# A change to a kernel

A Trainium2 kernel in Tile for eight cores. Each change is traced through the code before it is run; then its result is given, and at the end why.

## The inputs

From the reference program:

~~~python
D_MODEL = 1024
BATCH = 1
SEQ = 1024
DEPTH = 1
PLE_DIM = 256
D_RNN = 1280
RNN_BLOCKS = 10
RNN_BLOCK_W = D_RNN // RNN_BLOCKS
CONV_W = 4
LRU_C = 8.0
HEAD_DIM = 128
HEADS_PER_GROUP = 4
ATTN_PATTERNS = ((128, 1), (512, 4), (2048, 16))
N_GROUPS = len(ATTN_PATTERNS)
ATT_W = HEADS_PER_GROUP * HEAD_DIM
QKV_W = N_GROUPS * 3 * ATT_W
N_BRANCH = 2
N_IN = 2 * D_RNN + QKV_W + ATT_W + N_BRANCH * D_MODEL
ROPE_THETA = 10000.0
EPS = 1e-6
OFF_Z_RNN = D_RNN
OFF_QKV = 2 * D_RNN
OFF_Z_ATT = OFF_QKV + QKV_W
OFF_GATES = OFF_Z_ATT + ATT_W
kernel_name = "hybrid_rglru_dilated_attn_block"
_drawn_inputs = setup_float32
def setup_float32(seed: int = 0) -> dict:
    key = jax.random.key(0)
    ks = jax.random.split(key, 24)
    f32 = jnp.float32
    def nrm(k, shape, scale):
        return jax.random.normal(k, shape, f32) * scale
    u = jax.random.uniform(ks[9], (DEPTH, D_RNN), f32, minval=0.9, maxval=0.999)
    return {
        "x": nrm(ks[0], (BATCH, SEQ, D_MODEL), 1.0),
        "p": nrm(ks[1], (DEPTH, BATCH, SEQ, PLE_DIM), 1.0),
        "norm_mix": 1.0 + nrm(ks[2], (DEPTH, D_MODEL), 0.02),
        "w_in": nrm(ks[3], (DEPTH, D_MODEL, N_IN), D_MODEL ** -0.5),
        "b_in": nrm(ks[4], (DEPTH, N_IN), 0.01),
        "conv_w": nrm(ks[5], (DEPTH, CONV_W, D_RNN), CONV_W ** -0.5),
        "conv_b": nrm(ks[6], (DEPTH, D_RNN), 0.01),
        "w_rg_a": nrm(ks[7], (DEPTH, RNN_BLOCKS, RNN_BLOCK_W, RNN_BLOCK_W), RNN_BLOCK_W ** -0.5),
        "b_rg_a": nrm(ks[8], (DEPTH, D_RNN), 0.01),
        "w_rg_x": nrm(ks[10], (DEPTH, RNN_BLOCKS, RNN_BLOCK_W, RNN_BLOCK_W), RNN_BLOCK_W ** -0.5),
        "b_rg_x": nrm(ks[11], (DEPTH, D_RNN), 0.01),
        "lru_lambda": jnp.log(u) - jnp.log1p(-u),
        "q_norm": 1.0 + nrm(ks[12], (DEPTH, N_GROUPS, HEAD_DIM), 0.02),
        "k_norm": 1.0 + nrm(ks[13], (DEPTH, N_GROUPS, HEAD_DIM), 0.02),
        "w_o_rnn": nrm(ks[14], (DEPTH, D_RNN, D_MODEL), D_RNN ** -0.5),
        "w_o_att": nrm(ks[15], (DEPTH, ATT_W, D_MODEL), ATT_W ** -0.5),
        "w_out": nrm(ks[16], (DEPTH, D_MODEL, D_MODEL), D_MODEL ** -0.5),
        "norm_ple": 1.0 + nrm(ks[17], (DEPTH, D_MODEL), 0.02),
        "w_ple_gate": nrm(ks[18], (DEPTH, D_MODEL, D_MODEL), D_MODEL ** -0.5),
        "b_ple_gate": nrm(ks[19], (DEPTH, D_MODEL), 0.01),
        "w_ple": nrm(ks[20], (DEPTH, PLE_DIM, D_MODEL), PLE_DIM ** -0.5),
    }
def setup_float32(seed=0):
    import zlib
    import numpy as np
    out = dict(_drawn_inputs(seed))
    spreads = {}
    factors = {'norm_mix': 8.0,
     'b_in': 8.0,
     'conv_b': 24.238,
     'b_rg_a': 64.0,
     'b_rg_x': 64.0,
     'q_norm': 8.0,
     'k_norm': 8.0,
     'norm_ple': 64.0,
     'b_ple_gate': 64.0,
     'p': 3.089,
     'w_ple_gate': 4.625,
     'w_ple': 3.092}
    for name, (base, spread) in spreads.items():
        noise = np.random.default_rng([zlib.crc32(name.encode()), seed]).standard_normal(out[name].shape)
        drawn = base * np.exp(spread * noise) if base else spread * noise
        out[name] = __import__('jax').numpy.asarray(drawn.astype(out[name].dtype))
    for name, factor in factors.items():
        out[name] = (out[name] * factor).astype(out[name].dtype)
    return out
def setup_inputs():
    return {k: jnp.asarray(v).astype(jnp.bfloat16) for k, v in setup_float32(0).items()}
~~~

## The kernel

This version passes the check below.

~~~python
import numpy as np
import ml_dtypes
from concourse import mybir, bass
BF = mybir.dt.bfloat16
FH = mybir.dt.float16
F32 = mybir.dt.float32
ALU = mybir.AluOpType
ACTF = mybir.ActivationFunctionType
AX = mybir.AxisListType
GROUP = [list(range(8))]
OFF_QKV = 2560
OFF_ZA = OFF_QKV + 4608
OFF_G = OFF_ZA + 512
NEG = -1e30
SCALE = 128.0 ** -0.5
EPS = 1e-6
def input_shard_spec():
    return {"p": (None, None, ("core_a", "core_b", "hbm"), None)}
def _tables():
    bf = ml_dtypes.bfloat16
    pos = np.arange(1024, dtype=np.float64)
    inv = 10000.0 ** (-np.arange(0, 128, 2, dtype=np.float64) / 128)
    ang = pos[None, :] * inv[:, None]
    cs = np.zeros((2, 128, 2, 1024), np.float16)
    for s in range(2):
        order = np.concatenate([np.arange(s, 1024, 2), np.arange(1 - s, 1024, 2)])
        c, sn = np.cos(ang)[:, order], np.sin(ang)[:, order]
        cs[s, :, 0] = np.concatenate([c, c], 0)
        cs[s, :, 1] = np.concatenate([sn, sn], 0)
    mk = np.zeros((2, 128, 2048), np.float32)
    i = np.arange(128)[:, None]
    for s in range(2):
        for rho in range(2):
            c = np.arange(384)[None, :]
            uq = 2 * i + rho
            uk = c - 128
            own = (uk <= uq) & (uk >= uq - 64)
            if s == 0:
                oth = (uk <= uq - 1) & (uk >= uq - 64)
            else:
                oth = (uk <= uq) & (uk >= uq - 63)
            mk[s, :, rho * 768:rho * 768 + 384] = np.where(own, 0, NEG)
            mk[s, :, rho * 768 + 384:rho * 768 + 768] = np.roll(np.where(oth, 0, NEG), -128, axis=1)
        j = np.arange(128)[None, :]
        mk[s, :, 1536:1664] = np.where(j >= i, 0, NEG)
        mk[s, :, 1664:1792] = np.where(j <= i, 0, NEG)
        same = (i - j) % 4 == 0
        mk[s, :, 1792:1920] = np.where(same, 0, NEG)
        mk[s, :, 1920:2048] = np.where(same & (j <= i), 0, NEG)
    mk = mk.astype(bf)
    sel = np.zeros((8, 128, 2, 64), np.float32)
    for c in range(8):
        h = c // 2
        A = [c, 8, 9, 10 + c, 18, 19]
        A += [20 + g * 12 + j * 4 + h for g in range(3) for j in range(3)]
        A += [56 + h, 60 + c, 68 + c]
        A += [76 + k * 10 + c for k in range(4)]
        A += [76 + k * 10 + 8 + e for k in range(4) for e in range(2)]
        for col, r in enumerate(A):
            sel[c, r, 0, col] = 1
        Bc = []
        for base in (0, 10, 20, 30):
            Bc += [base + c, base + 8, base + 9]
        Bc += list(range(40, 62))
        for col, r in enumerate(Bc):
            sel[c, r, 1, 30 + col] = 1
    sel = sel.astype(bf)
    cc = np.zeros((8, 128, 20), np.float32)
    for c in range(8):
        cc[c, :, 0] = 0.0 if c == 0 else 1.0
        cc[c, :, 1] = 0.5 if c == 0 else 0.0
        for e in range(8):
            cc[c, :, 2 + e] = 1.0 if e < c else 0.0
            cc[c, :, 10 + e] = 0.0 if e < c else 1.0
    idt = np.zeros((128, 3, 128), np.float32)
    idt[:, 0] = np.eye(128)
    for o in range(64):
        idt[o + 64, 1, o] = -1.0
        idt[o, 1, o + 64] = 1.0
    idt[:, 2] = 1.0
    return cs, mk, sel, cc, idt.astype(np.float16)
def kernel(tc, ins, outs):
    with tc.manual_schedule(engines={mybir.EngineType.Activation, mybir.EngineType.PE}):
        _body(tc, ins, outs)
def _body(tc, ins, outs):
    nc = tc.nc
    cs_np, mk_np, sel_np, cc_np, idt_np = _tables()
    cs_d = nc.inline_tensor(cs_np, name="rope_tab")
    mk_d = nc.inline_tensor(mk_np, name="mask_tab")
    sel_d = nc.inline_tensor(sel_np, name="sel_tab")
    cc_d = nc.inline_tensor(cc_np, name="core_tab")
    idt_d = nc.inline_tensor(idt_np, name="ident_tab")
    pid = nc.partition_id()
    s = pid % 2
    so = 1 - s
    hh = pid // 2
    x = ins["x"][0]
    w_in = ins["w_in"][0].rearrange("(k p) n -> p k n", p=128)
    act, dve, pe, pool = nc.scalar, nc.vector, nc.tensor, nc.gpsimd
    def table(i):
        act.add_instruction(mybir.InstLoadActFuncSet(name=nc.get_next_instruction_name(), act_func_set_id=i, ins=[], outs=[]))
    EXP_TANH, LN_EXP = 0, 6
    with tc.tile_pool(name="main", bufs=1) as P, \
            tc.tile_pool(name="psum", bufs=6, space=bass.MemoryType.PSUM) as PS, \
            tc.tile_pool(name="psum2", bufs=2, space=bass.MemoryType.PSUM) as PS2:
        def wt(name, shape=(128, 1024), dt=BF):
            return P.tile(list(shape), dt, name=name, tag="w2k", bufs=28)
        def bank(dt=F32):
            return PS.tile([128, 512 if dt == F32 else 1024], dt, name="bank", tag="bank")
        idt = P.tile([128, 2, 128], FH, name="idt")
        act.dma_start(out=idt[:], in_=idt_d[:, 0:2, :])
        ident, perm = idt[:, 0], idt[:, 1]
        nm8 = P.tile([8, 128], BF, name="nm8")
        act.dma_start(out=nm8[:], in_=ins["norm_mix"][0].rearrange("(r c) -> r c", c=128))
        onesb = P.tile([128, 128], BF, name="onesb")
        pool.memset(onesb[:], 1.0)
        pA = P.tile([128, 128], BF, name="pA")
        pB = P.tile([128, 128], BF, name="pB")
        pool.memset(pA[:], 0.0)
        pool.memset(pB[:], 0.0)
        epsb = P.tile([128, 2], F32, name="epsb")
        pool.memset(epsb[:, 0:1], EPS)
        pool.memset(epsb[:, 1:2], 1e-18)
        pool.dma_start(out=pB[54:62, :], in_=ins["norm_ple"][0].rearrange("(r c) -> r c", c=128))
        sel = P.tile([128, 2, 64], BF, name="sel")
        act.dma_start(out=sel[:], in_=sel_d[bass.ds(pid, 1)].rearrange("o p a b -> p (o a) b"))
        table(LN_EXP)
        xs = []
        xr_d = x.rearrange("(u two) d -> two u d", two=2)
        def wcols(name, col):
            t = wt(name)
            nc.sync.dma_start(out=t[:].rearrange("p (k n) -> p k n", k=8), in_=w_in[:, :, bass.ds(col, 128)])
            return t[:].rearrange("p (k n) -> p k n", k=8)
        def wqkv(g, j):
            return wcols(f"w_{g}_{j}", OFF_QKV + g * 1536 + j * 512 + hh * 128)
        W = {}
        def load_x(t):
            xt = wt(f"x{t}")
            src = xr_d[bass.ds(s if t < 4 else so, 1), 128 * (t % 4):128 * (t % 4) + 128, :]
            nc.sync.dma_start(out=xt[:], in_=src.rearrange("o u d -> u (o d)"))
            xs.append(xt)
        for t in range(4):
            load_x(t)
        w_xm = wcols("w_xm", pid * 128)
        W[0, 1] = wqkv(0, 1)
        for t in range(4, 8):
            load_x(t)
        act.dma_start(out=pA[0:76, :], in_=ins["b_in"][0].rearrange("(r c) -> r c", c=128))
        act.dma_start(out=pA[76:116, :], in_=ins["conv_w"][0].rearrange("k (r c) -> (k r) c", c=128))
        for nm, o, n in (("conv_b", 0, 10), ("b_rg_a", 10, 10), ("b_rg_x", 20, 10), ("lru_lambda", 30, 10)):
            pool.dma_start(out=pB[o:o + n, :], in_=ins[nm][0].rearrange("(r c) -> r c", c=128))
        pool.dma_start(out=pB[40:43, :], in_=ins["q_norm"][0])
        pool.dma_start(out=pB[43:46, :], in_=ins["k_norm"][0])
        cc = P.tile([128, 20], F32, name="cc")
        act.dma_start(out=cc[:], in_=cc_d[bass.ds(pid, 1)].rearrange("o p a -> p (o a)"))
        W[0, 0] = wqkv(0, 0)
        cs = P.tile([128, 2, 1024], FH, name="cs")
        nc.sync.dma_start(out=cs[:], in_=cs_d[bass.ds(s, 1)].rearrange("o p a b -> p (o a) b"))
        W[0, 2] = wqkv(0, 2)
        rg = P.tile([128, 3, 2, 128], BF, name="rg")
        for j, nm in enumerate(("w_rg_a", "w_rg_x")):
            nc.sync.dma_start(out=rg[:, 0, j, :], in_=ins[nm][0][bass.ds(pid, 1)].rearrange("o i j -> i (o j)"))
            nc.sync.dma_start(out=rg[:, 1:3, j, :], in_=ins[nm][0][8:10].rearrange("o i j -> i o j"))
        w_xe = P.tile([128, 8, 256], BF, name="w_xe")
        nc.sync.dma_start(out=w_xe[:], in_=w_in[:, :, 1024:1280])
        bv = P.tile([1, 3, 128], BF, name="bv")
        b_in = ins["b_in"][0]
        nc.sync.dma_start(
            out=bv[:],
            in_=b_in[OFF_QKV:OFF_QKV + 4608].rearrange("(o g j n) -> o g j n", o=1, g=3, j=3)[:, :, 2, bass.ds(hh * 128, 128)])
        for g, j in ((1, 1), (1, 0), (1, 2), (2, 1), (2, 0), (2, 2)):
            W[g, j] = wqkv(g, j)
        w_za = wcols("w_za", OFF_ZA + hh * 128)
        mk = P.tile([128, 2048], BF, name="mk")
        nc.sync.dma_start(out=mk[:], in_=mk_d[bass.ds(s, 1)].rearrange("o p a -> p (o a)"))
        w_zm = wcols("w_zm", 1280 + pid * 128)
        w_ze = P.tile([128, 8, 256], BF, name="w_ze")
        nc.sync.dma_start(out=w_ze[:], in_=w_in[:, :, 2304:2560])
        w_g = [wcols(f"w_g{j}", OFF_G + 1024 * j + pid * 128) for j in range(2)]
        def t1k(name, dt=FH):
            return P.tile([128, 512], dt, name=name, tag="t_" + name, bufs=2)
        def r4(name):
            return P.tile([128, 1024], F32, name=name, tag="r4", bufs=5)
        def r2(name):
            return P.tile([128, 1028], FH, name=name, tag="r2", bufs=7)
        nmx = P.tile([128, 8], F32, name="nmx")
        pc = P.tile([128, 64], F32, name="pc")
        ph = P.tile([128, 64], F32, name="ph")
        hnT = P.tile([128, 8, 1026], FH, name="hnT", tag="hnT")
        dve.memset(hnT[:, :, 0:2], 0.0)
        ssq = P.tile([128, 8], F32, name="ssq")
        rst = P.tile([128, 8], F32, name="rst")
        xns = {}
        def norm_pair(t0):
            for t in (t0, t0 + 1):
                junk = P.tile([128, 2560], FH, name="junk", tag="S", bufs=2)
                if t % 2 == 0:
                    act.activation(junk[:, 0:1024], xs[t][:], ACTF.Square, accum_out=ssq[:, t:t + 1])
                else:
                    dve.scalar_tensor_tensor(out=junk[:, 0:1024], in0=xs[t][:], scalar=1.0, in1=xs[t][:],
                                             op0=ALU.mult, op1=ALU.mult, accum_out=ssq[:, t:t + 1])
            act.activation(rst[:, t0:t0 + 2], ssq[:, t0:t0 + 2], ACTF.Ln, scale=1.0 / 1024, bias=epsb[:, 0:1])
            act.activation(rst[:, t0:t0 + 2], rst[:, t0:t0 + 2], ACTF.Exp, scale=-0.5)
            for t in (t0, t0 + 1):
                xn = P.tile([128, 1024], FH, name="xn", tag="w2k", bufs=28)
                dve.tensor_scalar(out=xn[:], in0=xs[t][:], scalar1=rst[:, t:t + 1], scalar2=None, op0=ALU.mult)
                xns[t] = xn
        def transposes(half):
            for k in range(8):
                ps = bank(FH)
                for t in range(4):
                    pe.transpose(ps[:, 128 * t:128 * t + 128], xns[4 * half + t][:, 128 * k:128 * k + 128], ident)
                dst = hnT[:, k, 2 + 512 * half:2 + 512 * half + 512]
                if k % 2 == 0:
                    dve.tensor_scalar(out=dst, in0=ps[:, 0:512], scalar1=nmx[:, k:k + 1], scalar2=None, op0=ALU.mult)
                else:
                    act.activation(dst, ps[:, 0:512], ACTF.Copy, scale=nmx[:, k:k + 1])
        own = [hnT[:, k, 2:514] for k in range(8)]
        oth = [hnT[:, k, 514:1026] for k in range(8)]
        def proj(w, rhs, n=512):
            ps = bank()
            for k in range(8):
                pe.matmul(ps[:, 0:n], lhsT=w[:, k, :], rhs=rhs[k], start=(k == 0), stop=(k == 7))
            return ps
        warm = PS2.tile([128, 512], F32, name="po", tag="po")
        for i in range(48):
            pe.matmul(warm[:, 0:128], lhsT=onesb[:], rhs=onesb[:], start=True, stop=True)
        ident8 = P.tile([8, 8], BF, name="ident8")
        dve.tensor_copy(out=ident8[:], in_=ident[0:8, 0:8])
        ps = bank(BF)
        pe.transpose(ps[:, 0:8], nm8[:], ident8[:])
        norm_pair(0)
        dve.tensor_copy(out=nmx[:], in_=ps[:, 0:8])
        norm_pair(2)
        transposes(0)
        ps = bank()
        pe.matmul(ps[:, 0:64], lhsT=pA[:], rhs=sel[:, 0, :], start=True, stop=False)
        pe.matmul(ps[:, 0:64], lhsT=pB[:], rhs=sel[:, 1, :], start=False, stop=True)
        dve.tensor_copy(out=pc[:], in_=ps[:, 0:64])
        dve.tensor_scalar(out=ph[:], in0=pc[:], scalar1=0.5, scalar2=None, op0=ALU.mult)
        xr = r2("xr")
        dve.memset(xr[:, 0:3], 0.0)
        def x_main(off, rhs):
            ps = proj(w_xm, rhs)
            act.activation(xr[:, bass.ds(off + 3, 512, 2)], ps[:], ACTF.Identity, bias=pc[:, 0:1])
        Kt = {0: P.tile([128, 1024], FH, name="K0"), 1: P.tile([128, 512], FH, name="K1"), 2: P.tile([128, 512], FH, name="K2")}
        Qt = [P.tile([128, 512], FH, name=f"Q{g}") for g in range(3)]
        rqs = P.tile([128, 12], F32, name="rqs")
        pg = P.tile([128, 6, 128], FH, name="pg")
        for g in range(3):
            for j in range(2):
                pool.tensor_scalar(out=pg[:, 3 * j + g], in0=perm, scalar1=pc[:, 42 + 3 * j + g:43 + 3 * j + g], scalar2=None, op0=ALU.mult)
        class QK:
            def __init__(self, g, j, half):
                self.g, self.j, self.half = g, j, half
                c = 3 * g + j
                ps = proj(W[g, j], own if half == 0 else oth)
                self.raw = raw = t1k("raw")
                self.sq = sq = t1k("sq", BF)
                act.activation(raw[:], ps[:], ACTF.Identity, bias=pc[:, 6 + c:7 + c])
                pool.tensor_tensor(out=sq[:], in0=raw[:], in1=raw[:], op=ALU.mult)
            def rot(self):
                g, j, half, raw, sq = self.g, self.j, self.half, self.raw, self.sq
                gain = pc[:, 42 + 3 * j + g:43 + 3 * j + g]
                pr = bank()
                pe.matmul(pr[:], lhsT=pg[:, 3 * j + g], rhs=raw[:], start=True, stop=True)
                cos, sin = cs[:, 0, 512 * half:512 * half + 512], cs[:, 1, 512 * half:512 * half + 512]
                ta, tb = t1k("ta"), t1k("tb")
                dve.scalar_tensor_tensor(out=ta[:], in0=raw[:], scalar=gain, in1=cos, op0=ALU.mult, op1=ALU.mult)
                dve.tensor_tensor(out=tb[:], in0=pr[:], in1=sin, op=ALU.mult)
                pq = self.pq = bank()
                if j == 1:
                    pe.matmul(pq[:], lhsT=onesb[:], rhs=sq[:], start=True, stop=True)
                    dve.tensor_tensor(out=ta[:], in0=ta[:], in1=tb[:], op=ALU.add)
                    self.ta = ta
                else:
                    for b in range(2):
                        for rho in range(2):
                            i = 2 * b + rho
                            pe.matmul(pq[:, i:i + 1], lhsT=sq[:, 256 * b + rho:256 * b + 256:2], rhs=onesb[:, 0:1], start=True, stop=True)
                    dve.tensor_tensor(out=Qt[g][:], in0=ta[:], in1=tb[:], op=ALU.add)
            def norm(self):
                g, half, pq = self.g, self.half, self.pq
                if self.j == 1:
                    lk = t1k("lk", F32)
                    rk = t1k("rk")
                    act.activation(lk[:], pq[:], ACTF.Ln, scale=1.0 / 128, bias=epsb[:, 0:1])
                    act.activation(rk[:], lk[:], ACTF.Exp, scale=-0.5)
                    dve.tensor_tensor(out=Kt[g][:, 512 * half:512 * half + 512], in0=self.ta[:], in1=rk[:], op=ALU.mult)
                else:
                    act.activation(rqs[:, 4 * g:4 * g + 4], pq[:, 0:4], ACTF.Ln, scale=1.0 / 128, bias=epsb[:, 0:1])
                    act.activation(rqs[:, 4 * g:4 * g + 4], rqs[:, 4 * g:4 * g + 4], ACTF.Exp, scale=-0.5)
        V0 = P.tile([128, 8, 128], FH, name="V0")
        vb = P.tile([128, 3, 128], BF, name="vb")
        def v_bias():
            ps = bank()
            pe.matmul(ps[:, 0:384], lhsT=onesb[0:1, :], rhs=bv[0:1].rearrange("o g n -> o (g n)"), start=True, stop=True)
            dve.tensor_copy(out=vb[:].rearrange("p g n -> p (g n)"), in_=ps[:, 0:384])
        def v0(half):
            ps = bank()
            for t in range(4):
                o = 2 + 512 * half + 128 * t
                for k in range(8):
                    pe.matmul(ps[:, 128 * t:128 * t + 128], lhsT=hnT[:, k, o:o + 128], rhs=W[0, 2][:, k, :], start=(k == 0), stop=(k == 7))
            dve.tensor_tensor(out=V0[:, 4 * half:4 * half + 4, :], in0=ps[:].rearrange("p (t n) -> p t n", t=4),
                              in1=vb[:, 0:1].to_broadcast([128, 4, 128]), op=ALU.add)
        V12 = P.tile([128, 2, 2, 2, 128], FH, name="V12")
        def v12(g):
            ps = bank()
            for nb in range(2):
                for rho in range(2):
                    o = 2 + 256 * nb + rho
                    i = 2 * nb + rho
                    for k in range(8):
                        pe.matmul(ps[:, 128 * i:128 * i + 128], lhsT=hnT[:, k, o:o + 255:2], rhs=W[g, 2][:, k, :], start=(k == 0), stop=(k == 7))
            dve.tensor_tensor(out=V12[:, g - 1].rearrange("p a b n -> p (a b) n"), in0=ps[:].rearrange("p (t n) -> p t n", t=4),
                              in1=vb[:, g:g + 1].to_broadcast([128, 4, 128]), op=ALU.add)
        def silu(ps, n, col, zb, T):
            act.activation(zb, ps[:, 0:n], ACTF.Identity, scale=0.5, bias=ph[:, col:col + 1])
            act.activation(T, ps[:, 0:n], ACTF.Tanh, scale=0.5, bias=ph[:, col:col + 1])
        norm_pair(4)
        norm_pair(6)
        x_main(s, own)
        k0a = QK(0, 1, 0)
        q0 = QK(0, 0, 0)
        k0a.rot()
        transposes(1)
        q0.rot()
        k0a.norm()
        q0.norm()
        x_main(so, oth)
        hno = P.tile([128, 8, 132], FH, name="hno")
        pool.tensor_copy(out=hno[:, :, bass.ds(s, 66, 2)], in_=hnT[:, :, bass.ds(pid * 64, 66)])
        pool.tensor_copy(out=hno[:, :, bass.ds(so, 66, 2)], in_=hnT[:, :, bass.ds(pid * 64 + 512, 66)])
        xc = r2("xc")
        ca = r4("ca")
        cb = r4("cb")
        dve.tensor_scalar(out=ca[:], in0=xr[:, 0:1024], scalar1=pc[:, 18:19], scalar2=pc[:, 30:31], op0=ALU.mult, op1=ALU.add)
        dve.scalar_tensor_tensor(out=cb[:], in0=xr[:, 1:1025], scalar=pc[:, 19:20], in1=ca[:], op0=ALU.mult, op1=ALU.add)
        dve.scalar_tensor_tensor(out=ca[:], in0=xr[:, 2:1026], scalar=pc[:, 20:21], in1=cb[:], op0=ALU.mult, op1=ALU.add)
        dve.scalar_tensor_tensor(out=xc[:, 0:1024], in0=xr[:, 3:1027], scalar=pc[:, 21:22], in1=ca[:], op0=ALU.mult, op1=ALU.add)
        v_bias()
        v0(0)
        k0b = QK(0, 1, 1)
        v0(1)
        k0b.rot()
        k0b.norm()
        xre = P.tile([128, 2, 132], FH, name="xre")
        for e in range(2):
            ps = proj(w_xe[:, :, 128 * e:128 * e + 128], [hno[:, k, :] for k in range(8)], 132)
            act.activation(xre[:, e, :], ps[:, 0:132], ACTF.Identity, bias=pc[:, 1 + e:2 + e])
        dve.tensor_scalar(out=xre[:, :, 0:4], in0=xre[:, :, 0:4], scalar1=cc[:, 0:1], scalar2=None, op0=ALU.mult)
        lam = pc[:, 39:42]
        sp = P.tile([128, 4, 3], F32, name="sp")
        act.activation(sp[:, 0], lam, ACTF.Abs)
        act.activation(sp[:, 1], sp[:, 0], ACTF.Exp, scale=-1.0)
        act.activation(sp[:, 2], sp[:, 1], ACTF.Ln, bias=1.0)
        dve.tensor_scalar(out=sp[:, 3], in0=lam, scalar1=-1.0, scalar2=0.0, op0=ALU.mult, op1=ALU.max)
        lsc = P.tile([128, 3, 3], F32, name="lsc")
        dve.tensor_tensor(out=lsc[:, 1], in0=sp[:, 2], in1=sp[:, 3], op=ALU.add)
        dve.tensor_scalar(out=lsc[:, 0], in0=lsc[:, 1], scalar1=-4.0, scalar2=None, op0=ALU.mult)
        dve.tensor_scalar(out=lsc[:, 1], in0=lsc[:, 1], scalar1=4.0, scalar2=None, op0=ALU.mult)
        xce = P.tile([128, 2, 128], FH, name="xce")
        ce = P.tile([128, 10, 128], F32, name="ce", tag="S", bufs=2)[:, 0:4].rearrange("p (a e) t -> p a e t", a=2)
        for e in range(2):
            w = lambda k: pc[:, 22 + 2 * k + e:23 + 2 * k + e]
            dve.tensor_scalar(out=ce[:, 0, e], in0=xre[:, e, 1:129], scalar1=w(0), scalar2=pc[:, 31 + e:32 + e], op0=ALU.mult, op1=ALU.add)
            dve.scalar_tensor_tensor(out=ce[:, 1, e], in0=xre[:, e, 2:130], scalar=w(1), in1=ce[:, 0, e], op0=ALU.mult, op1=ALU.add)
            dve.scalar_tensor_tensor(out=ce[:, 0, e], in0=xre[:, e, 3:131], scalar=w(2), in1=ce[:, 1, e], op0=ALU.mult, op1=ALU.add)
            dve.scalar_tensor_tensor(out=xce[:, e], in0=xre[:, e, 4:132], scalar=w(3), in1=ce[:, 0, e], op0=ALU.mult, op1=ALU.add)
        table(EXP_TANH)
        Tr = r4("Tr")
        Ti = r2("Ti")
        Tre = P.tile([128, 2, 128], F32, name="Tre")
        Tie = P.tile([128, 2, 128], FH, name="Tie")
        trs = P.tile([128, 2], F32, name="trs")
        rps = {}
        for n in range(2):
            for j in range(2):
                rps[n, j] = bank()
                pe.matmul(rps[n, j][:], lhsT=rg[:, 0, j, :], rhs=xc[:, 512 * n:512 * n + 512], start=True, stop=True)
            act.activation(Tr[:, 512 * n:512 * n + 512], rps[n, 0][:], ACTF.Tanh, scale=0.5, bias=ph[:, 33:34])
            act.activation(Ti[:, 512 * n:512 * n + 512], rps[n, 1][:], ACTF.Tanh, scale=0.5, bias=ph[:, 36:37])
        k1 = QK(1, 1, 0)
        th = r4("th")
        a = r4("a")
        a2 = r4("a2")
        act.activation(a[:], Tr[:], ACTF.Exp, scale=lsc[:, 0, 0:1], bias=lsc[:, 0, 0:1])
        act.activation(th[:], Tr[:], ACTF.Tanh, scale=lsc[:, 1, 0:1], bias=lsc[:, 1, 0:1])
        pool.tensor_tensor(out=a2[:], in0=a[:], in1=a[:], op=ALU.mult)
        for j in range(2):
            ps = bank()
            for e in range(2):
                pe.matmul(ps[:, 128 * e:128 * e + 128], lhsT=rg[:, 1 + e, j, :], rhs=xce[:, e, :], start=True, stop=True)
            for e in range(2):
                src = ps[:, 128 * e:128 * e + 128]
                b = ph[:, 34 + 3 * j + e:35 + 3 * j + e]
                act.activation(Tre[:, e] if j == 0 else Tie[:, e], src, ACTF.Tanh, scale=0.5, bias=b)
        v12(1)
        k1.rot()
        the = P.tile([128, 2, 128], F32, name="the")
        ae = P.tile([128, 2, 128], F32, name="ae")
        a2e = P.tile([128, 2, 128], F32, name="a2e")
        car = P.tile([128, 4], F32, name="car")
        for e in range(2):
            dve.tensor_scalar(out=Tre[:, e], in0=Tre[:, e], scalar1=1.0, scalar2=lsc[:, 1, 1 + e:2 + e], op0=ALU.add, op1=ALU.mult)
        dve.tensor_reduce(out=trs[:], in_=Tre[:], axis=AX.X, op=ALU.add)
        act.activation(ae[:], Tre[:], ACTF.Exp, scale=-1.0)
        act.activation(the[:], Tre[:], ACTF.Tanh)
        act.activation(car[:, 0:2], trs[:], ACTF.Exp, scale=-1.0)
        dve.tensor_tensor(out=a2e[:], in0=ae[:], in1=ae[:], op=ALU.mult)
        dve.scalar_tensor_tensor(out=a2e[:], in0=a2e[:], scalar=1.0, in1=the[:], op0=ALU.add, op1=ALU.mult)
        dve.scalar_tensor_tensor(out=a2[:], in0=a2[:], scalar=1.0, in1=th[:], op0=ALU.add, op1=ALU.mult)
        q1 = QK(1, 0, 0)
        k2 = QK(2, 1, 0)
        q1.rot()
        table(LN_EXP)
        mu = r2("mu")
        mue = P.tile([128, 2, 128], FH, name="mue")
        act.activation(a2e[:], a2e[:], ACTF.Ln, scale=0.25, bias=epsb[:, 1:2])
        act.activation(mue[:], a2e[:], ACTF.Exp, scale=0.5)
        act.activation(a2[:], a2[:], ACTF.Ln, scale=0.25, bias=epsb[:, 1:2])
        act.activation(mu[:, 0:1024], a2[:], ACTF.Exp, scale=0.5)
        dve.memset(mu[:, 0:1], 0.5)
        dve.tensor_scalar(out=mue[:, :, 0:1], in0=mue[:, :, 0:1], scalar1=cc[:, 0:1], scalar2=cc[:, 1:2], op0=ALU.mult, op1=ALU.add)
        v = r2("v")
        ve = P.tile([128, 2, 128], FH, name="ve")
        dve.scalar_tensor_tensor(out=ve[:], in0=Tie[:], scalar=1.0, in1=xce[:], op0=ALU.add, op1=ALU.mult)
        dve.scalar_tensor_tensor(out=v[:, 0:1024], in0=Ti[:, 0:1024], scalar=1.0, in1=xc[:, 0:1024], op0=ALU.add, op1=ALU.mult)
        dve.tensor_tensor(out=ve[:], in0=ve[:], in1=mue[:], op=ALU.mult)
        dve.tensor_tensor(out=v[:, 0:1024], in0=v[:, 0:1024], in1=mu[:, 0:1024], op=ALU.mult)
        he = P.tile([128, 2, 128], F32, name="he")
        for e in range(2):
            dve.tensor_tensor_scan(out=he[:, e], data0=ae[:, e], data1=ve[:, e], initial=0.0, op0=ALU.mult, op1=ALU.add)
        dve.tensor_copy(out=car[:, 2:4], in_=he[:, :, 127])
        cg = P.tile([128, 8, 4], F32, name="cg")
        with tc.collective(replica_groups=GROUP, shared_outs=[cg[:]], sems=1) as c1:
            inc = c1.remote_dma_broadcast_einops(cg[:], car[:], remote_sem=c1.sems[0], repeat="R p c -> S p R c")
            c1.wait_inc(c1.sems[0], inc, acquire=[cg[:]])
        k1.norm()
        q1.norm()
        v12(2)
        k2.rot()
        q2 = QK(2, 0, 0)
        k2.norm()
        ps_za = proj(w_za, own)
        q2.rot()
        q2.norm()
        hm = r2("hm")
        dve.tensor_tensor_scan(out=hm[:, 0:1024], data0=a[:], data1=v[:, 0:1024], initial=0.0, op0=ALU.mult, op1=ALU.add)
        table(EXP_TANH)
        zab, zaT = t1k("raw"), t1k("ta")
        zat = P.tile([128, 512], FH, name="zat")
        sa = P.tile([128, 8, 64], FH, name="sa")
        ra = P.tile([128, 8, 64], FH, name="ra")
        sav = sa[:].rearrange("p c i -> p (c i)")
        class Tile4:
            def __init__(self, b, rho):
                self.b, self.rho = b, rho
                self.n0 = n0 = 256 if b == 0 else 384
                self.base = base = 0 if b == 0 else 128
                mo = 128 if b == 0 else 0
                n12 = 128 * (b + 1)
                self.qc = qc = slice(256 * b + rho, 256 * b + 256, 2)
                self.S = S = P.tile([128, 1280], F32, name="S", tag="S", bufs=2)
                self.m4 = m4 = P.tile([128, 8], F32, name="m4", tag="m4", bufs=4)
                qi = 2 * b + rho
                col = 0
                idx = 0
                def mm(ps, po, n, kap, g):
                    pe.matmul(ps[:, po:po + n], lhsT=Qt[g][:, qc], rhs=kap, start=True, stop=True)
                def mask(ps, n, g, m):
                    nonlocal col, idx
                    dve.tensor_tensor_reduce(out=S[:, col:col + n], in0=ps, in1=m, scale=rqs[:, 4 * g + qi:4 * g + qi + 1],
                                             scalar=-3e38, op0=ALU.add, op1=ALU.max, accum_out=m4[:, idx:idx + 1])
                    col += n
                    idx += 1
                ka = [Kt[0][:, 512 * o + base:512 * o + base + n0] for o in range(2)]
                if b == 0:
                    ps = bank()
                    for o in range(2):
                        mm(ps, n0 * o, n0, ka[o], 0)
                    mask(ps[:, 0:512], 512, 0, mk[:, 768 * rho + 128:768 * rho + 640])
                else:
                    pss = [bank(), bank()]
                    mm(pss[0], 0, 384, ka[0], 0)
                    mm(pss[1], 0, 256, ka[1][:, 128:384], 0)
                    mm(pss[1], 256, 128, ka[1][:, 0:128], 0)
                    for o in range(2):
                        mask(pss[o][:, 0:n0], n0, 0, mk[:, 768 * rho + 384 * o:768 * rho + 384 * o + n0])
                ps = bank()
                for g in (1, 2):
                    mm(ps, 256 * (g - 1), n12, Kt[g][:, rho:rho + 2 * n12 - 1:2], g)
                for g in (1, 2):
                    mb = 1536 + 256 * (g - 1) + (128 if b == 0 else 0)
                    mask(ps[:, 256 * (g - 1):256 * (g - 1) + n12], n12, g, mk[:, mb:mb + n12])
                dve.tensor_reduce(out=m4[:, 4:5], in_=m4[:, 0:idx], axis=AX.X, op=ALU.max)
                dve.tensor_scalar(out=m4[:, 5:6], in0=m4[:, 4:5], scalar1=-SCALE, scalar2=None, op0=ALU.mult)
                self.col = col
            def exp(self):
                S, m4, col = self.S, self.m4, self.col
                self.Pt = Pt = P.tile([128, 1280], FH, name="Pt", tag="Pt", bufs=3)
                act.activation(Pt[:, 0:col], S[:, 0:col], ACTF.Exp, scale=SCALE, bias=m4[:, 5:6], accum_out=m4[:, 6:7])
                dve.reciprocal(out=m4[:, 7:8], in_=m4[:, 6:7])
                self.dg = dg = P.tile([128, 128], FH, name="dg", tag="dg", bufs=2)
                dve.tensor_scalar(out=dg[:], in0=ident, scalar1=m4[:, 7:8], scalar2=None, op0=ALU.mult)
            def pt(self):
                nch = self.col // 128
                b, rho, n0, base = self.b, self.rho, self.n0, self.base
                self.PT = PT = P.tile([128, 10, 128], FH, name="PT", tag="PT", bufs=2)
                for c0 in range(0, nch, 4):
                    c1_ = min(nch, c0 + 4)
                    ps = bank()
                    for c in range(c0, c1_):
                        pe.matmul(ps[:, 128 * (c - c0):128 * (c - c0) + 128], lhsT=self.Pt[:, 128 * c:128 * c + 128], rhs=self.dg[:], start=True, stop=True)
                    dst = PT[:, c0:c1_].rearrange("p c q -> p (c q)")
                    if c0 == 4:
                        dve.tensor_copy(out=dst, in_=ps[:, 0:128 * (c1_ - c0)])
                    else:
                        act.copy(out=dst, in_=ps[:, 0:128 * (c1_ - c0)])
            def pv(self):
                nch = self.col // 128
                b, rho, n0, base = self.b, self.rho, self.n0, self.base
                vs = []
                for o in range(2):
                    for c in ((1, 2, 0) if (b, o) == (1, 1) else range(n0 // 128)):
                        vs.append(V0[:, 4 * o + base // 128 + c, :])
                for g in (1, 2):
                    for nb in range(b + 1):
                        vs.append(V12[:, g - 1, nb, rho, :])
                assert len(vs) == nch
                po = PS2.tile([128, 512], F32, name="po", tag="po")
                for c in range(nch):
                    pe.matmul(po[:, 0:128], lhsT=vs[c], rhs=self.PT[:, c, :], start=(c == 0), stop=(c == nch - 1))
                dve.tensor_tensor(out=sav[:, self.qc], in0=po[:, 0:128], in1=zat[:, self.qc], op=ALU.mult)
        silu(ps_za, 512, 15, zab[:], zaT[:])
        dve.scalar_tensor_tensor(out=zat[:], in0=zaT[:], scalar=1.0, in1=zab[:], op0=ALU.add, op1=ALU.mult)
        zb, zT = r2("zb"), r2("zT")
        def z_main(off, rhs):
            ps = proj(w_zm, rhs)
            silu(ps, 512, 3, zb[:, bass.ds(off, 512, 2)], zT[:, bass.ds(off, 512, 2)])
        ze = P.tile([128, 2, 2, 128], FH, name="ze")
        snd = P.tile([128, 8, 3, 2, 64], FH, name="snd")
        rcv = P.tile([128, 8, 3, 2, 64], FH, name="rcv")
        def gate(j, off, rhs):
            ps = proj(w_g[j], rhs)
            dst = snd[:, :, 1 + j].rearrange("p c a i -> p c (a i)")[:, :, bass.ds(off * 64, 64)]
            act.activation(dst, ps[:].rearrange("p (c i) -> p c i", c=8), ACTF.Tanh, scale=0.5, bias=ph[:, 16 + j:17 + j])
        z_main(s, own)
        T0 = Tile4(0, 0)
        T1 = Tile4(0, 1)
        T0.exp()
        cp = P.tile([128, 3, 2, 8], F32, name="cp")
        for e in range(2):
            dve.tensor_tensor(out=cp[:, 0, e], in0=cg[:, :, e], in1=cc[:, 2:10], op=ALU.mult)
            dve.tensor_tensor(out=cp[:, 0, e], in0=cp[:, 0, e], in1=cc[:, 10:18], op=ALU.add)
            dve.tensor_tensor(out=cp[:, 1, e], in0=cg[:, :, 2 + e], in1=cc[:, 2:10], op=ALU.mult)
            dve.tensor_tensor_scan(out=cp[:, 2, e], data0=cp[:, 0, e], data1=cp[:, 1, e], initial=0.0, op0=ALU.mult, op1=ALU.add)
            dve.tensor_tensor_scan(out=he[:, e], data0=ae[:, e], data1=ve[:, e], initial=cp[:, 2, e, 7:8], op0=ALU.mult, op1=ALU.add)
        z_main(so, oth)
        T1.exp()
        T2 = Tile4(1, 0)
        dve.scalar_tensor_tensor(out=zb[:, 0:1024], in0=zT[:, 0:1024], scalar=1.0, in1=zb[:, 0:1024], op0=ALU.add, op1=ALU.mult)
        for e in range(2):
            ps = proj(w_ze[:, :, 128 * e:128 * e + 128], [hno[:, k, 4:132] for k in range(8)], 128)
            silu(ps, 128, 4 + e, ze[:, 0, e], ze[:, 1, e])
        T0.pt()
        T3 = Tile4(1, 1)
        gate(0, s, own)
        T2.exp()
        T0.pv()
        T1.pt()
        dve.scalar_tensor_tensor(out=ze[:, 0], in0=ze[:, 1], scalar=1.0, in1=ze[:, 0], op0=ALU.add, op1=ALU.mult)
        gate(0, so, oth)
        T3.exp()
        T1.pv()
        gate(1, s, own)
        gate(1, so, oth)
        for par in range(2):
            dve.tensor_tensor(
                out=snd[:, :, 0, par, :],
                in0=hm[:, par:1024:2].rearrange("p (c i) -> p c i", c=8),
                in1=zb[:, par:1024:2].rearrange("p (c i) -> p c i", c=8), op=ALU.mult)
        yx = P.tile([128, 2, 2, 64], FH, name="yx")
        for par in range(2):
            dve.tensor_tensor(out=yx[:, :, par, :], in0=he[:, :, par::2], in1=ze[:, 0, :, par::2], op=ALU.mult)
        with tc.collective(replica_groups=GROUP, shared_outs=[rcv[:]], sems=1) as c2:
            inc = c2.remote_dma_broadcast_einops(
                rcv[:].rearrange("p c a b i -> p c (a b i)"), snd[:].rearrange("p c a b i -> p c (a b i)"),
                remote_sem=c2.sems[0], rearrange="R p S f -> S p R f")
            c2.wait_inc(c2.sems[0], inc, acquire=[rcv[:]])
        T2.pt()
        T3.pt()
        T2.pv()
        T3.pv()
        with tc.collective(replica_groups=GROUP, shared_outs=[ra[:]], sems=1) as c3:
            inc = c3.remote_dma_broadcast_einops(ra[:], sa[:], remote_sem=c3.sems[0], rearrange="R p S f -> S p R f")
            c3.wait_inc(c3.sems[0], inc, acquire=[ra[:]])
        table(LN_EXP)
        def wrows(name, key, n):
            src = ins[key][0].rearrange("(k p) n -> p k n", p=128)
            r = []
            for k in range(n):
                t = wt(f"{name}{k}")
                nc.sync.dma_start(out=t[:], in_=src[:, k, :])
                r.append(t)
            return r
        w_or = wrows("w_or", "w_o_rnn", 10)
        pin = P.tile([128, 256], BF, name="pin")
        psrc = ins["p"][0, 0].rearrange("(i two) k -> two i k", two=2)
        for par in range(2):
            nc.sync.dma_start(out=pin[64 * par:64 * par + 64, :], in_=psrc[par])
        w_pl = wrows("w_pl", "w_ple", 2)
        w_oa = wrows("w_oa", "w_o_att", 4)
        xres = wt("xres")
        xsrc = x.rearrange("(c i two) d -> c two i d", two=2, i=64)
        for par in range(2):
            nc.sync.dma_start(out=xres[64 * par:64 * par + 64, :], in_=xsrc[bass.ds(pid, 1), par].rearrange("o i d -> i (o d)"))
        w_ou = wrows("w_ou", "w_out", 8)
        w_pg = wrows("w_pg", "w_ple_gate", 8)
        bpg = P.tile([1, 1024], BF, name="bpg")
        nc.sync.dma_start(out=bpg[:], in_=ins["b_ple_gate"][0:1, :])
        identb = P.tile([128, 2, 128], BF, name="identb")
        dve.tensor_copy(out=identb[:, 0], in_=ident)
        dve.tensor_scalar(out=identb[:, 1], in0=ident, scalar1=2.0, scalar2=None, op0=ALU.mult)
        ps = bank(BF)
        for k in range(2):
            pe.transpose(ps[:, 128 * k:128 * k + 128], pin[:, 128 * k:128 * k + 128], identb[:, 0])
        pT = P.tile([128, 2, 128], BF, name="pT")
        dve.tensor_copy(out=pT[:].rearrange("p a b -> p (a b)"), in_=ps[:, 0:256])
        peh = r4("peh")
        for n in range(2):
            ps = bank()
            for k in range(2):
                pe.matmul(ps[:], lhsT=pT[:, k, :], rhs=w_pl[k][:, 512 * n:512 * n + 512], start=(k == 0), stop=(k == 1))
            act.mul(peh[:, 512 * n:512 * n + 512], ps[:], 0.5)
        yk = [rcv[:, r, 0].rearrange("p a i -> p (a i)") for r in range(8)]
        yk += [yx[:, e].rearrange("p a i -> p (a i)") for e in range(2)]
        mg = P.tile([128, 8, 128], BF, name="mg", tag="w2k", bufs=28)
        yrs = r4("yrs")
        for q in range(2):
            ps = bank()
            for d in range(4):
                dd = 4 * q + d
                for k in (8, 9, 0, 1, 2, 3, 4, 5, 6, 7):
                    pe.matmul(ps[:, 128 * d:128 * d + 128], lhsT=w_or[k][:, 128 * dd:128 * dd + 128], rhs=yk[k], start=(k == 8), stop=(k == 7))
            dve.scalar_tensor_tensor(
                out=yrs[:, 512 * q:512 * q + 512].rearrange("p (d t) -> p d t", d=4),
                in0=rcv[:, 4 * q:4 * q + 4, 1].rearrange("p d a i -> p d (a i)"), scalar=1.0,
                in1=ps[:].rearrange("p (d t) -> p d t", d=4), op0=ALU.add, op1=ALU.mult)
        ops = [PS2.tile([128, 512], F32, name="po", tag="po") for n in range(2)]
        for n in range(2):
            pe.matmul(ops[n][:], lhsT=identb[:, 1], rhs=xres[:, 512 * n:512 * n + 512], start=True, stop=False)
        for q in range(2):
            ps = bank()
            for d in range(4):
                dd = 4 * q + d
                for k in range(4):
                    pe.matmul(ps[:, 128 * d:128 * d + 128], lhsT=w_oa[k][:, 128 * dd:128 * dd + 128],
                              rhs=ra[:, 2 * k:2 * k + 2].rearrange("p a i -> p (a i)"), start=(k == 0), stop=(k == 3))
            tmp = t1k("lk", F32)
            dve.scalar_tensor_tensor(
                out=tmp[:].rearrange("p (d t) -> p d t", d=4),
                in0=rcv[:, 4 * q:4 * q + 4, 2].rearrange("p d a i -> p d (a i)"), scalar=1.0,
                in1=ps[:].rearrange("p (d t) -> p d t", d=4), op0=ALU.add, op1=ALU.mult)
            dve.tensor_tensor(out=mg[:, 4 * q:4 * q + 4].rearrange("p d t -> p (d t)"), in0=tmp[:], in1=yrs[:, 512 * q:512 * q + 512], op=ALU.add)
        x1p = r4("x1p")
        fs = P.tile([128, 8], F32, name="fs")
        junk2 = P.tile([128, 2560], FH, name="junk2", tag="S", bufs=2)
        xh = P.tile([128, 1024], FH, name="xh", tag="w2k", bufs=28)
        rnT = P.tile([128, 8, 128], FH, name="rnT", tag="w2k", bufs=28)
        for kh in range(2):
            for n in range(2):
                for k in range(4 * kh, 4 * kh + 4):
                    pe.matmul(ops[n][:], lhsT=mg[:, k, :], rhs=w_ou[k][:, 512 * n:512 * n + 512], start=False, stop=(k == 7))
        gps = [bank() for n in range(2)]
        def to_chan(n):
            act.activation(xh[:, 512 * n:512 * n + 512], ops[n][:], ACTF.Copy, scale=0.5)
            ps = bank(FH)
            for d in range(4):
                k = 4 * n + d
                pe.transpose(ps[:, 128 * d:128 * d + 128], xh[:, 128 * k:128 * k + 128], ident)
            for d in range(4):
                k = 4 * n + d
                dve.tensor_scalar(out=rnT[:, k, :], in0=ps[:, 128 * d:128 * d + 128], scalar1=pc[:, 56 + k:57 + k], scalar2=1.0 / 64, op0=ALU.mult, op1=ALU.mult)
        def gate_half(kh, n):
            for k in range(4 * kh, 4 * kh + 4):
                pe.matmul(gps[n][:], lhsT=rnT[:, k, :], rhs=w_pg[k][:, 512 * n:512 * n + 512], start=(k == 0), stop=False)
        to_chan(0)
        gate_half(0, 0)
        to_chan(1)
        gate_half(0, 1)
        for n in range(2):
            act.activation(junk2[:, 512 * n:512 * n + 512], ops[n][:], ACTF.Square, scale=0.5, accum_out=fs[:, n:n + 1])
        dve.tensor_tensor(out=fs[:, 2:3], in0=fs[:, 0:1], in1=fs[:, 1:2], op=ALU.add)
        act.activation(fs[:, 3:4], fs[:, 2:3], ACTF.Ln, scale=1.0 / 1024, bias=epsb[:, 0:1])
        act.activation(fs[:, 4:5], fs[:, 3:4], ACTF.Exp, scale=0.5)
        act.activation(fs[:, 5:6], fs[:, 3:4], ACTF.Exp, scale=-0.5)
        table(EXP_TANH)
        rms = P.tile([128, 1], FH, name="rms")
        dve.tensor_scalar(out=rms[:], in0=fs[:, 4:5], scalar1=1.0 / 64, scalar2=None, op0=ALU.mult)
        dve.tensor_scalar(out=fs[:, 6:7], in0=fs[:, 5:6], scalar1=32.0, scalar2=None, op0=ALU.mult)
        gate_half(1, 0)
        ps = bank()
        pe.matmul(ps[0:1, 0:128], lhsT=rms[:], rhs=ident, start=True, stop=True)
        rrow = P.tile([1, 128], FH, name="rrow")
        dve.tensor_copy(out=rrow[:], in_=ps[0:1, 0:128])
        for n in range(2):
            dve.scalar_tensor_tensor(out=x1p[:, 512 * n:512 * n + 512], in0=ops[n][:], scalar=0.5, in1=peh[:, 512 * n:512 * n + 512], op0=ALU.mult, op1=ALU.add)
        fin = P.tile([128, 2, 512], BF, name="fin", tag="w2k", bufs=28)
        every = P.tile([128, 2, 8, 512], BF, name="every", tag="hnT")
        od = outs[0][0].rearrange("(c i two) d -> two i c d", two=2, i=64)
        for n in range(2):
            if n == 1:
                gate_half(1, 1)
            pe.matmul(gps[n][:], lhsT=rrow[:], rhs=bpg[:, 512 * n:512 * n + 512], start=False, stop=True)
            T = t1k("lk", F32)
            act.activation(T[:], gps[n][:], ACTF.Tanh, scale=fs[:, 6:7])
            dve.tensor_tensor(out=T[:], in0=T[:], in1=peh[:, 512 * n:512 * n + 512], op=ALU.mult)
            dve.tensor_tensor(out=fin[:, n], in0=T[:], in1=x1p[:, 512 * n:512 * n + 512], op=ALU.add)
        with tc.collective(replica_groups=GROUP, shared_outs=[every[:]], sems=2) as c4:
            inc = [c4.remote_dma_broadcast_einops(every[:, n], fin[:, n], remote_sem=c4.sems[n], repeat="R p f -> S p R f") for n in range(2)]
            for n in range(2):
                c4.wait_inc(c4.sems[n], inc[n], acquire=[every[:, n]])
        for n in range(2):
            for par in range(2):
                nc.sync.dma_start(out=od[par, :, :, 512 * n:512 * n + 512], in_=every[64 * par:64 * par + 64, n])
~~~

## The check

Each version is built for the chip and then run in the instruction-level simulator with its race detector on. The run must end, and the outputs must be finite and agree with the reference within bounds. A version can fail by a data race, a semaphore race, a deadlock, NaN or inf, wrong values, a read of memory that it has not written, or a refusal by the build. The simulator fills memory that was never written with NaN and refuses most reads of bytes that still belong to an earlier tile. Tile gives a tile its slot at its first write; tiles of one tag take their slots in the order in which the code first writes them, while other ready work may be reordered; a deadlock over slots is found when the kernel is built.

## Change 1, to the kernel above

~~~diff
--- before.py
+++ after.py
@@ -1,6 +1,8 @@
 import numpy as np
 import ml_dtypes
 from concourse import mybir, bass
+from concourse.libnrt import CoreAddress, get_dma_mask_from_physical
+from concourse.replica_groups import logical_to_physical_core_id
 BF = mybir.dt.bfloat16
 FH = mybir.dt.float16
 F32 = mybir.dt.float32
@@ -719,9 +721,17 @@
             dve.tensor_tensor(out=T[:], in0=T[:], in1=peh[:, 512 * n:512 * n + 512], op=ALU.mult)
             dve.tensor_tensor(out=fin[:, n], in0=T[:], in1=x1p[:, 512 * n:512 * n + 512], op=ALU.add)
         with tc.collective(replica_groups=GROUP, shared_outs=[every[:]], sems=2) as c4:
-            inc = [c4.remote_dma_broadcast_einops(every[:, n], fin[:, n], remote_sem=c4.sems[n], repeat="R p f -> S p R f") for n in range(2)]
-            for n in range(2):
-                c4.wait_inc(c4.sems[n], inc[n], acquire=[every[:, n]])
+            for arm in tc.SwitchCoreId([mybir.EngineType.Pool]):
+                me = arm.logical % 8
+                chip = [logical_to_physical_core_id(arm.logical - me + r, arm.node_id_4) for r in range(8)]
+                to = CoreAddress.from_physical(chip[0])
+                masks = [get_dma_mask_from_physical(c, chip[0]) for c in chip]
+                for n in range(2):
+                    c4.remote_dma(every[:, n, me], fin[:, n], remote_sem=c4.sems[n], pid=to.pnc, routing_id=to.rid,
+                                  dma_engine_mask=masks[me])
+                if me == 0:
+                    for n in range(2):
+                        c4.wait_inc(c4.sems[n], sum(bin(m).count("1") for m in masks), acquire=[every[:, n]])
         for n in range(2):
             for par in range(2):
                 nc.sync.dma_start(out=od[par, :, :, 512 * n:512 * n + 512], in_=every[64 * par:64 * par + 64, n])
~~~

### Trace

1. The diff by hunk.
 - Imports: `CoreAddress`, `get_dma_mask_from_physical` and `logical_to_physical_core_id` are added. No buffer is touched.
 - Collective `c4`: the two `remote_dma_broadcast_einops(every[:, n], fin[:, n], ...)` sends are removed, with the two unconditional `wait_inc` calls.
 - In their place a `tc.SwitchCoreId` over the Pool engine has one arm per core. It sends `fin[:, n]` to `every[:, n, me]` at one address, `CoreAddress.from_physical(chip[0])`. It waits on `c4.sems[n]` only under `if me == 0:`.
 - Unchanged but affected: the four final `nc.sync.dma_start` calls, which read `every`. Buffers: `fin` (tag w2k) and `every` (tag hnT). Semaphores: `c4.sems[0]` and `c4.sems[1]`. PSUM is not touched.

2. Names and indices.
 - `me = arm.logical % 8`: logical core 0 gives 0, core 3 gives 3, core 7 gives 7.
 - `chip` holds the physical ids of logical cores `arm.logical - me + r`; r = 0..7 gives logical cores 0..7 for a group starting at 0. `chip[0]` is core 0 in every arm.
 - `masks[r]` is the mask for the path between `chip[r]` and `chip[0]`. The arm passes `masks[me]`, its own path, and the list has eight entries, so index 7 is legal.

3. Shapes. Is the destination the same shape as the source?
 - `every` is `[128, 2, 8, 512]`, so `every[:, n, me]` is `[128, 512]` BF. `fin` is `[128, 2, 512]`, so `fin[:, n]` is `[128, 512]` BF.
 - The old pattern `repeat="R p f -> S p R f"` put sender R at row R of the 8-axis. The new index `me` names the same row.
 - Core 0 would therefore receive senders 0, 3 and 7 at rows 0, 3 and 7, 1024 bytes per partition each. The shapes agree, and the eight rows of one half are disjoint.

4. The semaphore count on core 0. Can the wait pass before all eight senders have landed?
 - For n = 0 each arm sends once with `remote_sem=c4.sems[0]`; for n = 1 once with `c4.sems[1]`. The halves do not share a semaphore.
 - The wait amount is `sum(bin(m).count("1") for m in masks)`, the total of set engine bits over the eight sender paths. This fits the Trainium skill's DMA page, where each participating engine's last descriptor adds one after its data has landed.
 - The skill does not state that `remote_dma` posts exactly one per set mask bit, and the builder's definition is left out. If it does, every sender is needed to reach the total: with one missing, the sum is short by that sender's bits. The printed lines show no early pass on core 0.

5. The source `fin`. Is it written before it is sent? Both halves are written by `dve.tensor_tensor(out=fin[:, n], in0=T[:], ...)` ahead of the collective, under the same name. Tile records that write before the read of `fin[:, n]` inside the arm. The send is SBUF to SBUF, so no PSUM operand is involved.

6. Core 0's destination. May a peer write `every` while core 0 still reads `hnT` bytes in the slot?
 - `hnT` takes 8 × 1026 × 2 = 16416 bytes per partition, and `every` takes 2 × 8 × 512 × 2 = 16384, in the same one-slot tag.
 - The last readers of `hnT` are the projections through `own` and `oth`, such as `gate(1, so, oth)`, before `c2`.
 - `shared_outs=[every[:]]` still declares the buffer to the collective. Peers cannot finish `fin` without core 0's data from `c2` and `c3`: `yk` reads `rcv` and the `w_oa` product reads `ra`. Core 0 sends `snd` only after its gates have filled it from the final `hnT` projections. That chain closes the suspicion for core 0.

7. Who writes `every` on cores 1 to 7?
 - Before, the broadcast wrote row R of `every` on every destination S, so core 5 had all eight rows of both halves.
 - Now `pid=to.pnc, routing_id=to.rid` names `chip[0]` in all eight arms. In arm 0 core 0 writes its own row 0; in arm 3 core 3 writes row 3 of core 0; in arm 7 core 7 writes row 7 of core 0. No arm addresses core 1, 3 or 7.
 - No other instruction in the code names `every` as an output. Its only mentions are the `P.tile` call, the collective and the final DMAs. On seven cores the bytes written under that name number zero.

8. Who reads `every` on cores 1 to 7?
 - The closing loop is outside the arms: `nc.sync.dma_start(out=od[par, :, :, 512 * n:512 * n + 512], in_=every[64 * par:64 * par + 64, n])`, for n = 0, 1 and par = 0, 1.
 - It has no test of `pid`, so core 5 issues all four transfers. At n = 0, par = 0 it reads partitions 0..63, rows 0..7, 512 columns. At n = 1, par = 1 it reads partitions 64..127 of the second half. All 128 × 16384 bytes are read.
 - The removed unconditional waits do not matter on these cores, because nothing arrives there to wait for.

9. What do those bytes hold?
 - The slot carries the tag `hnT`, so they last held fp16 normalised activations, written by `dst = hnT[:, k, ...]` and the memset of columns 0 and 1.
 - `every` took the slot over through the collective's declared output, yet no store followed on cores 1 to 7. The first final DMA there reads bytes of an earlier tile.
 - The check refuses such a read. If the declaration alone counted as a write, the same bytes read as bf16 would reach that core's output as finite but unrelated values.

10. Could those outputs be irrelevant? `input_shard_spec` shards only `p`; the printed lines contain no output rule. Whether core 0's output alone is compared is not shown. It would not remove the read in step 8, since the simulator runs the read on all cores.

11. Hang check. Cores 1 to 7 have no `wait_inc`, so they go straight on. Core 0 waits for sends that each peer issues unconditionally. No wait cycle appears in the printed lines.

12. Weighing. Core 0 traces cleanly, subject to the unseen increment rule. The certain fault is on the seven other cores, on every schedule: the unguarded output DMA reads a buffer that no core has written. The refused stale read is met before any comparison of values; wrong values are the second possibility. The change reads as a gather to core 0, with real data still sent, not as a stub. The forecast is a read of another tile's leftover bytes.

Verdict before the run: it reads memory that it has not written, or goes out of bounds (chance of passing: 10 in 100).

### Result

The version read memory that it had not written, or went out of bounds.

~~~text
concourse.bass_interp.WorkerFailure: Worker process crashed during simulation: 4 (exit code 1), 5 (exit code 1), 8 (exit code 1)
Worker 4 raised RuntimeError: Attempt to read data for sbuf tensor every_1491 (id: 223) accessed memory that's potentially conflicting with
- hnT_201 (line 191, id: 45)
(The other workers' errors are in this exception's `raised`, and on stderr.)
~~~

## Why change 1 failed

Another version passed the same check. Against the failing version:

~~~diff
--- before.py
+++ after.py
@@ -93,6 +93,7 @@
     cc_d = nc.inline_tensor(cc_np, name="core_tab")
     idt_d = nc.inline_tensor(idt_np, name="ident_tab")
     pid = nc.partition_id()
+    pid_sp = nc.sync.partition_id()
     s = pid % 2
     so = 1 - s
     hh = pid // 2
@@ -732,6 +733,7 @@
                 if me == 0:
                     for n in range(2):
                         c4.wait_inc(c4.sems[n], sum(bin(m).count("1") for m in masks), acquire=[every[:, n]])
-        for n in range(2):
-            for par in range(2):
-                nc.sync.dma_start(out=od[par, :, :, 512 * n:512 * n + 512], in_=every[64 * par:64 * par + 64, n])
+        with tc.If(pid_sp == 0):
+            for n in range(2):
+                for par in range(2):
+                    nc.sync.dma_start(out=od[par, :, :, 512 * n:512 * n + 512], in_=every[64 * par:64 * par + 64, n])
~~~

In every arm the send goes to `CoreAddress.from_physical(chip[0])`, so only core 0's `every` receives rows. The closing loop of `nc.sync.dma_start(... in_=every[64 * par:64 * par + 64, n])` stands outside the arms and runs on all eight cores. On a core other than 0 no instruction stores into `every`, whose slot shares the one-buffer tag `hnT`. Its first access there is that output DMA, over bytes last written as `hnT`. The message names exactly this pair: a read of `every_1491` against `hnT_201`. Workers 4, 5 and 8 are listed as crashed.

The announced wait does not help. A `wait_inc` inside an arm holds later accesses of `acquire=` on that core, for its count; after the join, where the others' counts are padded, no bytes have arrived on those cores either.

In the kernel before the change the broadcast gave every core all eight rows. The repair's `with tc.If(pid_sp == 0):` confines the four DMAs to core 0, with `pid_sp` read on the sync engine; that removes the read and so cures it.

On a chip the seven cores would store stale activations to their own output. Whether those outputs are consumed is not printed, so harm there is unclear; not run.

The trace in hindsight. The forecast was right. Steps 7 and 8 decided it: every arm addresses `chip[0]`, and the output loop carries no core test. The message confirms step 9's refused read of `hnT` bytes. Step 10's open question, whether core 0's output alone counts, is partly answered: a version whose DMAs run on core 0 only passes. The sizes recount: 8 × 1026 × 2 = 16416 and 2 × 8 × 512 × 2 = 16384 bytes per partition. Step 4 rested on a builder rule left out, and its total is untested by this message. Step 11's reason for "go straight on" is false: after the join the output DMAs on cores 1 to 7 wait for core 0's count too, and they pass only because the join pads the other arms up to it. Its absence of a hang was not contradicted by the failure reported.

To carry over. When a broadcast to all cores becomes a gather to one, check that each later read of the destination buffer is confined to the core that receives it, since the other cores still run the unguarded reads on bytes of the slot's earlier tile.
